# A change to a kernel

A Trainium2 kernel in raw Bass. Each change is traced through the code before it is run; then its result is given, and at the end why.

## The inputs

From the reference program:

~~~python
D_MODEL = 1024
BATCH = 1
SEQ = 512
DEPTH = 1
DEC_BATCH = 8
DEC_SEQ = 4
PAST_LEN = 2048
PAGE_SIZE = 128
D_MIX = D_MODEL
NSA_WIDTH = D_MIX // 2
GM_WIDTH = D_MIX - NSA_WIDTH
HEAD_DIM = 64
N_HEADS = NSA_WIDTH // HEAD_DIM
N_KV = 2
HPG = N_HEADS // N_KV
KV_WIDTH = N_KV * HEAD_DIM
L_BLK = 64
N_SEL = 16
WINDOW = 512
WIN_QBLK = 128
SEL_QBLK = 16
CMP_HIDDEN = 2 * HEAD_DIM
GM_DIM = 64
GM_GROUPS = GM_WIDTH // GM_DIM
CHUNK = 128
N_EGROUPS = 4
EXPERTS_PER_GROUP = 4
N_EXPERTS = N_EGROUPS * EXPERTS_PER_GROUP
TOP_K = 2
EXPERT_HIDDEN = 512
N_PROJ = NSA_WIDTH + 6 * KV_WIDTH + 3 * N_HEADS + 2 * GM_WIDTH
EPS = 1e-6
NEG_INF = -1e30
kernel_name = 'hymba_gmlp_nsa_hmoe_step'
~~~

The reference program's inputs, by name, type and shape:

~~~text
x_prompt: float32 [1, 512, 1024]
x_sample: float32 [8, 4, 1024]
cache_cmp_kv: float32 [1, 160, 128, 2, 2, 64]
cache_sel_kv: float32 [1, 160, 128, 2, 2, 64]
state_win_kv: float32 [1, 8, 512, 2, 2, 64]
page_table: int32 [8, 16]
norm1_g: float32 [1, 1024]
w_in: float32 [1, 1024, 2328]
pe_cmp: float32 [1, 2, 64, 64]
w_cmp1: float32 [1, 2, 4096, 128]
w_cmp2: float32 [1, 2, 128, 64]
gm_ln_g: float32 [1, 8, 64]
gm_ln_b: float32 [1, 8, 64]
w_spatial: float32 [1, 8, 128, 128]
b_spatial: float32 [1, 8, 128]
out_norm_g: float32 [1, 1024]
w_out: float32 [1, 1024, 1024]
norm2_g: float32 [1, 1024]
w_router_group: float32 [1, 1024, 4]
b_router_group: float32 [1, 4]
w_router_expert: float32 [1, 1024, 16]
b_router_expert: float32 [1, 16]
w_gate_e: float32 [1, 16, 1024, 512]
w_up_e: float32 [1, 16, 1024, 512]
w_down_e: float32 [1, 16, 512, 1024]
final_norm_g: float32 [1024]
~~~

## The kernel

This version passes the check below. Parts that the changes do not touch are left out, as marked.

~~~python
from contextlib import ExitStack
import numpy as np
import concourse.bass as bass
from concourse import mybir
F32 = mybir.dt.float32
I32 = mybir.dt.int32
U32 = mybir.dt.uint32
ALU = mybir.AluOpType
ACT = mybir.ActivationFunctionType
AX = mybir.AxisListType.X
P = 128
D = 1024
KD = D // P
SEQ = 512
NB, NT = 8, 4
NS = NB * NT
TOK = SEQ + NS
PT = SEQ // P
TILES = PT + 1
ROWS = [P] * PT + [NS]
# ... lines 21 to 28 left out
W = 512
# ... lines 30 to 63 left out
C_ID, C_ONE, C_TRI, C_IE = 0, 128, 256, 384
# ... lines 65 to 136 left out
def hybrid_layer(nc, t, o):
    scratch_h2 = nc.dram_tensor("h2_rows", (TOK, D), F32, kind="Internal").ap()
    scratch_x3 = nc.dram_tensor("x3_rows", (TOK + CAP, D), F32, kind="Internal").ap()
    with ExitStack() as ctx:
# ... lines 141 to 143 left out
        def sem(name):
            if name not in sems:
                sems[name] = ctx.enter_context(nc.semaphore(name))
            return sems[name]
# ... lines 148 to 152 left out
        kvn = sb("kvn", [P, TILES, W])
        ugr = sb("ugr", [P, TILES * W])
        vnr = sb("vnr", [P, TILES * W])
        tabs = sb("tabs", [P, 4096])
# ... lines 157 to 162 left out
        vcp = sb("vcp", [P, W])
# ... lines 164 to 166 left out
        vec = sb("vec", [P, 3 * KD])
        pages = sb("pages", [1, P], I32)
        small = sb("small", [P, 160])
# ... lines 170 to 184 left out
        pb = [ps[:, i, :] for i in range(8)]
        ident = cst[:, C_ID:C_ID + P]
# ... lines 187 to 202 left out
        lng = tabs[:, 0:512]
        lnb = tabs[:, 512:1024]
        wst = tabs[:, 1024:2048].rearrange("p (g n) -> p g n", g=GM)
        lsq = tabs[:, 2048:2560]
        wss = tabs[0:NS, 2560:2816].rearrange("p (g n) -> p g n", g=GM)
        bst = tabs[:, 2816:2824]
        bss = tabs[0:NS, 2824:2832]
        lst = tabs[:, 2832:2872]
# ... lines 211 to 218 left out
        prob = [tabs[:, 1024 * k:1024 * (k + 1)].rearrange("p (g n) -> p g n", g=G) for k in range(3)]
        pts = [xr[:, 3072 + 1024 * k:4096 + 1024 * k].rearrange("p (g n) -> p g n", g=G) for k in range(2)]
        xc = rt[:, 224:352]
        distance = tabs[:, 3072:3584]
        oT = [tabs[:, 3584:4096], xr[:, 2048:2560]]
        pair_scaled = xr[:, 2560:3072]
# ... lines 225 to 231 stand in the diff
        br = work[:, 2208:2228]
        wrg = work[:, 2240:2496].rearrange("p (c n) -> p c n", c=KD)
        brg = work[:, 2496:2520]
        quarter_sum = work[:, 2520:2544]
# ... lines 236 to 238 left out
        xe = [ugr[:, 1024 * k:1024 * (k + 1)] for k in range(2)]
        xeT = [vnr[:, 1024 * k:1024 * (k + 1)].rearrange("p (c n) -> p c n", c=KD) for k in range(2)]
# ... lines 241 to 257 left out
        up_slots = (ring[:, 5, :], ring[:, 3, :], tabs[:, :])
# ... lines 259 to 284 left out
        gf = [buf[:, PT * W:TILES * W] for buf in (ugr, vnr)]
        pt_quarters = x2[:, PT, 0:256]
        gf_quarters = x2[:, PT, 256:512]
        same_row = x2[:, PT, 512:512 + P]
        four_units = x2[:, PT, 768:768 + NS]
        SQUARED = (0, 1, PT, 2, 3)
        y_last = tabs[:, 1024:2048]
        token_row = work[:, 0:TOK]
        rows_of_last = cst[:, C_SL:C_SL + TOK]
        down_slots = ([ring[:, 0, D * f:D * f + D] for f in range(FE)], [ring[:, 1, D * f:D * f + D] for f in range(FE)],
                      [work[:, D:2 * D], work[:, 2 * D:3 * D], xr[:, SLOT:SLOT + D], cst[:, C_HS:C_HS + D]])
# ... lines 296 to 307 left out
        def after(eng, name, value):
            if not isinstance(value, int) or value > 0:
                eng.wait_ge(sem(name), value)
# ... lines 311 to 365 left out
        ORDER = (0, 1, 2, PT, 3)
        block = ctx.enter_context(nc.Block())
        @block.sync
        def _(sp):
            def load(dst, src, name):
                sp.dma_start(dst, src).then_inc(sem(name), 16)
# ... lines 372 to 376 left out
            load(vec[:, 0:KD], t["g1"], "g1_in")
# ... lines 378 to 384 left out
            load(vec[:, KD:2 * KD], t["gout"], "pe_in")
            load(pe[:, :, :], t["pe"], "pe_in")
            load(w2[:, :, :], t["w2"], "pe_in")
            load(g2w, t["g2"].to_broadcast([32, D]), "pe_in")
# ... lines 389 to 392 left out
            load(lng, t["ln_g"].to_broadcast([P, 512]), "gm_in")
            load(lnb, t["ln_b"].to_broadcast([P, 512]), "gm_in")
            load(tabs[:, 1024:2048], t["ws_t"], "gm_in")
            load(tabs[0:NS, 2560:2816], t["ws_s"], "gm_in")
# ... lines 397 to 427 left out
            def x_rows(i, name):
                load(x2[0:ROWS[i], i, :], t["x"][i * P:i * P + ROWS[i], :], name)
# ... lines 430 to 443 left out
            w_out(0)
            sp.wait_ge(sem("samp_pv"), 2)
            w_out(1)
            sp.wait_ge(sem("attn_done"), 1)
            for i in range(2, TILES):
# ... lines 449 to 455 stand in the diff
                    return t[name][e]
                return t[name][bass.ds(e, 1), :, :].rearrange("o p n -> (o p) n")
            def gate(e, n, par, turn):
                after(sp, "g_mm", n)
                load(ring[:, WG[par], :], slab("w_gate", e), "wg_in%d" % par)
            def gate_in_turn(e, n):
                after(sp, "g_mm", n - 2)
                load(gate_slots[n % 3], slab("w_gate", e), "wg_in%d" % (n % 3))
            def up(e, n, par, turn):
                after(sp, "u_mm", n)
                load(ring[:, WU[par], :], slab("w_up", e), "wu_in%d" % par)
            def up_in_turn(e, n):
# ... lines 468 to 474 left out
                after(sp, "u_mm", {2: 0, 3: 0, 4: 1}.get(n, n - 2))
# ... lines 476 to 483 left out
            def down(e, n, par, turn):
                after(sp, "y_mm", 2 * n)
# ... lines 486 to 488 left out
            for n in range(FIXED):
                load(ring[:, n, :], slab("w_down", n), "wd_in%d" % n)
            sp.wait_ge(sem("osamp_mm"), 1)
            up_in_turn(1, 1)
# ... lines 493 to 499 stand in the diff
            def expert_of(n):
                return sp.value_load(expert_at[0:1, n - FIXED:n - FIXED + 1], min_val=0, max_val=E - 1)
            placed = {FIXED: expert_of(FIXED)}
            sp.wait_ge(sem("xe_in0"), 16)
            gate_in_turn(placed[2], 2)
            sp.wait_ge(sem("logit_mm"), 2 * TILES - 1)
            for k in range(2):
                sp.wait_ge(sem("h2_out%d" % k), 16 * (3 - k))
# ... lines 508 to 512 left out
            def down_in_turn(n):
                after(sp, "y_mm", 2 * n - 4)
                if n == E - 1:
                    for f in range(FE):
                        load(down_slots[n % 3][f], slab("w_down", placed[n])[:, D * f:D * f + D], "wd_last%d" % f)
# ... lines 518 to 521 left out
                for f in range(FE - 1 if n == FIXED else 0, FE):
                    if n == FIXED:
                        sp.wait_ge(sem("u_mm"), 2)
                    load(down_slots[2][f], slab("w_down", placed[n])[:, D * f:D * f + D], "wd_in2")
            for n in range(FIXED + 1, E):
                if n == E - 1:
                    down_in_turn(n - 1)
                if n == FIXED + 2:
# ... lines 530 to 532 left out
                    for f in range(FE - 1):
                        load(down_slots[2][f], slab("w_down", placed[FIXED])[:, D * f:D * f + D], "wd_in2")
# ... lines 535 to 548 left out
            for i in (2, 0, 1, 3):
                load(x2[:, i, :], scratch_x3[i * P:i * P + P, :], "x3_in%d" % i)
            sp.wait_ge(sem("y_mm"), 2 * E - 2)
            load(pt_quarters, scratch_x3[SEQ:TOK, :].rearrange("p (q n) -> q p n", q=4), "vectors_in")
            load(gf_quarters, t["gf"].rearrange("o (q n) -> q o n", q=4).to_broadcast([4, NS, 256]), "vectors_in")
            for i in NORM_ORDER[0:TILES - 2]:
                sp.wait_ge(sem("out_ready"), NORMED[i] + 1)
                sp.dma_start(o[0][i * P:(i + 1) * P, :], x2[:, i, :]).then_inc(sem("stored"), 16)
            i = NORM_ORDER[TILES - 1]
            for n in range(2):
                sp.wait_ge(sem("out_ready"), TILES + n)
                sp.dma_start(o[0][i * P:(i + 1) * P, W * n:W * n + W], x2[:, i, W * n:W * n + W]).then_inc(sem("stored"), 16)
            sp.wait_ge(sem("stored"), 16 * (TILES + 4))
        @block.tensor
        def _(te):
            def mm(out, lhsT, rhs, start=True, stop=True):
                return nc.tensor.matmul(out, lhsT, rhs, start=start, stop=stop)
            def position_bias():
# ... lines 567 to 569 left out
                for k in range(KD):
                    nc.tensor.transpose(pb[7][:, 128 + 32 * k:160 + 32 * k], g2w[:, P * k:P * k + P], ident[0:32, 0:32])
# ... lines 572 to 631 left out
            def turned(n):
                nb, i = divmod(n, TILES)
                rows = ROWS[i]
# ... lines 635 to 639 left out
                for m in range(turn[nb]):
# ... lines 641 to 646 left out
                    ins = nc.tensor.transpose(bank[:, 128 * m:128 * m + rows], src, ident[0:rows, 0:rows])
                ins.then_inc(sem("turned"), 1)
            def small_scores(hf):
# ... lines 650 to 653 left out
                after(te, "samp_o", hf)
# ... lines 655 to 668 left out
            def importance(hf):
# ... lines 670 to 672 left out
                nc.tensor.transpose(pb[STREAM][0:32, 0:128], small[:, 96:128], ident).then_inc(sem("imp_mm"), 1)
            def window_turned(hf):
# ... lines 675 to 679 left out
                nc.tensor.transpose(pb[SMALL][0:32, 0:128], pwin[:, WIN:WINW], ident).then_inc(sem("win_turned"), 1)
# ... lines 681 to 691 left out
            def selected_turned(hf, m):
# ... lines 693 to 698 left out
                if m == 3:
                    nc.tensor.transpose(pb[SMALL][0:32, 0:128], psel[:, PAST:SELW], ident).then_inc(sem("sel_turned"), 1)
# ... lines 701 to 748 left out
            def compressed_turned(c):
                te.wait_ge(sem("pcp_ready"), c + 1)
                nc.tensor.transpose(pb[7][:, 128:256], xc, ident).then_inc(sem("pct_mm"), 1)
# ... lines 752 to 872 left out
            def mix_turn(r):
# ... lines 874 to 884 left out
                ins.then_inc(sem("mix_used"), 1)
            wo = ring[:, 4:6, :].rearrange("p s n -> p (s n)").rearrange("p (k n) -> p k n", k=KD)
            def out_product(r, n):
# ... lines 888 to 894 left out
                if i == PT:
                    for k in range(KD):
                        for q in range(4):
                            ins = mm(pb[5][NS * q:NS * q + NS, 0:256], mixT[r % 2][:, k, 0:NS],
                                     wo[:, k, 256 * q:256 * q + 256], k == 0, k == KD - 1)
                            if k == KD - 1 and q % 2:
                                ins.then_inc(sem("out_mm"), 1)
# ... lines 902 to 910 left out
                ins.then_inc(sem("out_mm"), 1)
# ... lines 912 to 933 left out
            def rows_in_columns(r, h):
                i = ORDER[r]
                rows = ROWS[i]
                te.wait_ge(sem("x2_ready"), 2 * r + h + 1)
                if r == 0:
                    te.wait_ge(sem("osamp_out"), 1)
# ... lines 940 to 945 left out
            def router_parts(r):
# ... lines 947 to 956 left out
                ins.then_inc(sem("logit_mm"), 1)
            def router_sum(r):
# ... lines 959 to 961 left out
                mm(pb[7][0:rows, 256:280], part_logits[r % 2][:, 0:rows], quarter_sum).then_inc(sem("logit_mm"), 1)
# ... lines 963 to 1061 left out
            def gate_up(e, n, par, turn, light_done=None, cap=CAP, in_turn=False):
                te.wait_ge(sem("xt_ready"), 2 * n + 2)
# ... lines 1064 to 1100 left out
            def light_gate_up(n):
                te.wait_ge(sem("xt_ready"), 2 * n + 2)
# ... lines 1103 to 1148 left out
            def middle_gate_up(n):
                te.wait_ge(sem("xt_ready"), 2 * n + 2)
# ... lines 1151 to 1193 left out
            def tiny_gate_up(n):
                te.wait_ge(sem("xt_ready"), 2 * n + 2)
# ... lines 1196 to 1212 left out
            def tiny_turned(n):
# ... lines 1214 to 1216 left out
                nc.tensor.transpose(pb[5 + 2 * (n % 2)][:, 0:P], h_tiny, ident).then_inc(sem("hl_turned"), 1)
# ... lines 1218 to 1320 left out
        def _(act):
# ... lines 1322 to 1342 left out
            def samples_projected(nb, n, bank):
# ... lines 1344 to 1348 left out
                for j in range(4):
                    r = slice(NS * j, NS * j + NS)
                    if nb >= BLK_V:
                        ins = A((vn, ug)[nb - BLK_V][0:NS, PT, P * j:P * j + P], bank[r, 0:P], ACT.Gelu_apprx_tanh,
                                scale=rtok[r, PT:TILES])
# ... lines 1354 to 1360 left out
                    else:
                        keys = min(70 * j + 70, 256) - 70 * j
                        ins = A(kvn[0:NS, PT, 256 + 70 * j:256 + 70 * j + keys], bank[r, 0:keys], ACT.Copy,
                                scale=rtok[r, PT:TILES])
# ... lines 1365 to 1367 left out
            def projected(n):
# ... lines 1369 to 1374 left out
                elif nb >= BLK_V:
                    A((vn, ug)[nb - BLK_V][0:rows, i, :], bank[0:rows, :], ACT.Gelu_apprx_tanh, scale=rtok[0:rows, i:i + 1]).then_inc(sem("proj_out"), 1)
                elif nb == BLK_Q:
                    if i >= 2:
                        act.wait_ge(sem("turned"), i - 1)
                    for g in range(G):
                        ins = A(stg[0:rows, n % 2, :].rearrange("p (h g d) -> p g h d", h=HPG, g=G)[:, g],
                                bank[0:rows, :].rearrange("p (g h d) -> p g h d", h=HPG, g=G)[:, g],
                                ACT.Copy, scale=rsq[0:rows, i:i + 1])
                    ins.then_inc(sem("proj_out"), 1)
                elif nb == BLK_KC:
                    if i == 0:
                        act.wait_ge(sem("turned"), TILES)
                    A(stk[0:rows, i % 4, :], bank[0:rows, 0:256], ACT.Copy, scale=rtok[0:rows, i:i + 1])
                    A(kvn[0:rows, i, 0:256], bank[0:rows, 256:512], ACT.Copy, scale=rtok[0:rows, i:i + 1]).then_inc(sem("proj_out"), 1)
                else:
                    A(kvn[0:rows, i, 256:512], bank[0:rows, 0:256], ACT.Copy, scale=rtok[0:rows, i:i + 1])
                    A(gates[0:rows, i, :], bank[0:rows, 256:280], ACT.Copy, scale=rtok[0:rows, i:i + 1]).then_inc(sem("proj_out"), 1)
            def importance(hf):
                act.wait_ge(sem("imp_mm"), hf + 1)
                nc.scalar.copy(ptc[hf], pb[STREAM][0:32, 0:128]).then_inc(sem("ptc_out"), 1)
            def compressed_weights(hf):
                act.wait_ge(sem("cmp_biased"), hf + 1)
                A(small[:, 96:128], small[:, 96:128], ACT.Exp, scale=-1.0, bias=small[:, 128:129],
                  accum_out=small[:, 131:132]).then_inc(sem("pc_exp"), 1)
            def window_weights(hf):
                act.wait_ge(sem("win_biased"), hf + 1)
                A(pwin, pwin, ACT.Exp, scale=-1.0, bias=small[:, 130:131],
                  accum_out=small[:, 133:134]).then_inc(sem("pw_ready"), 1)
            def window_turned(hf):
                act.wait_ge(sem("win_turned"), hf + 1)
                nc.scalar.copy(pwin[:, 0:WIN], pb[STREAM][:, :])
                nc.scalar.copy(ptcw, pb[SMALL][0:32, 0:128]).then_inc(sem("ptw_out"), 1)
            def selected_weights(hf):
                act.wait_ge(sem("sel_low"), hf + 1)
                A(psel, psel, ACT.Exp, scale=-1.0, bias=small[:, 129:130],
                  accum_out=small[:, 132:133]).then_inc(sem("ps_ready"), 1)
            def selected_turned(hf, m):
                act.wait_ge(sem("sel_turned"), 5 * hf + m + 1)
                nc.scalar.copy(psel[:, 512 * m:512 * m + 512], pb[STREAM][:, :]).then_inc(sem("pts_out"), 1)
                if m == 3:
                    act.wait_ge(sem("sel_turned"), 5 * hf + 5)
                    nc.scalar.copy(ptcs, pb[SMALL][0:32, 0:128]).then_inc(sem("pts_out"), 1)
# ... lines 1418 to 1430 left out
            def compressed_exp(c):
                act.wait_ge(sem("pcx_ready"), c + 1)
                A(xc, xc, ACT.Exp, scale=-1.0).then_inc(sem("pce_ready"), 1)
            def compressed_out(c):
                act.wait_ge(sem("pcv_mm"), c + 1)
                for k in range(2):
                    nc.scalar.copy(ov[:, 2 * c + k, :], pb[7 - k][:, :]).then_inc(sem("pcv_ready"), 1)
            def exponentials(s):
# ... lines 1439 to 1444 left out
                for h in hs:
                    for g in range(G):
# ... lines 1447 to 1449 left out
                        A(v, v, ACT.Exp, scale=-1.0, bias=rt[:, 160 + u % 32:161 + u % 32],
                          accum_out=rt[:, total:total + 1]).then_inc(sem("probs"), 1)
                        u += 1
            def probs_out(s):
# ... lines 1454 to 1458 left out
                nc.scalar.copy(pts[s % 2][:, 0, 0:n], pb[4][:, 0:n]).then_inc(sem("pt_out0"), 1)
            def results_out(pair, s):
                act.wait_ge(sem("pv_mm"), s + 1)
                after(act, "o_turned", pair - 1)
                nc.scalar.copy(oT[pair % 2], pb[6][:, :]).then_inc(sem("oT_ready"), 1)
# ... lines 1464 to 1467 left out
            nc.scalar.copy(vec[:, 2 * KD:3 * KD], pb[7][:, 128:384].rearrange("p (k n) -> p k n", k=KD)[:, :, 0])
            nc.scalar.copy(peb[:, :], pb[7][:, 500:502]).then_inc(sem("peb_ready"), 1)
# ... lines 1470 to 1478 left out
            A(gates[:, :, :], gates[:, :, :], ACT.Exp, scale=-1.0).then_inc(sem("gate_exp"), 1)
# ... lines 1480 to 1491 left out
            for n in range(2):
                ins = nc.scalar.copy(kvn[32 + 32 * n:64 + 32 * n, PT, :], pb[7][32 * n:32 * n + 32, :])
# ... lines 1494 to 1506 left out
            def gated_square(i):
                after(act, "mix_sq", i)
                A(vcp[0:ROWS[i], :], ug[0:ROWS[i], i, :], ACT.Square,
                  accum_out=rt[0:ROWS[i], 362 + i:363 + i]).then_inc(sem("mix_sq"), 1)
            def mix_square(i, junk):
                act.wait_ge(sem("mix_sq"), TILES + ORDER.index(i))
                A(junk, ov[0:ROWS[i], i, :], ACT.Square, accum_out=rt[0:ROWS[i], 367 + i:368 + i]).then_inc(sem("mix_sq"), 1)
# ... lines 1514 to 1516 left out
            def mixed(r):
                rows = ROWS[ORDER[r]]
                act.wait_ge(sem("mix_used"), r + 1)
                if r >= 2:
                    act.wait_ge(sem("out_mm"), 2 * (r - 1))
                for k in range(KD):
                    A(mixT[r % 2][:, k, 0:rows], pb[k // 4][:, P * (k % 4):P * (k % 4) + rows],
                      ACT.Copy, scale=vec[:, KD + k:KD + k + 1]).then_inc(sem("mixT_ready"), 1)
            def square_of(r, n):
                i = ORDER[r]
                act.wait_ge(sem("x2_ready"), 2 * r + n + 1)
                after(act, "x2_sq", 2 * r + n)
                A(work[0:ROWS[i], 2560:3072], x2[0:ROWS[i], i, W * n:W * n + W], ACT.Square,
                  accum_out=small[0:ROWS[i], 16 + 2 * i + n:17 + 2 * i + n]).then_inc(sem("x2_sq"), 1)
            def root_of(r):
                i = ORDER[r]
                act.wait_ge(sem("recip"), 5 + r)
                A(small[:, 48 + i:49 + i], small[:, 48 + i:49 + i], ACT.Sqrt).then_inc(sem("rstd"), 1)
            def normed(r):
# ... lines 1536 to 1544 stand in the diff
                after(act, "logit_mm", 2 * r - 1)
                nc.scalar.copy(h2T[:, 0:4, 0:rows],
                               pb[2][:, :].rearrange("p (k n) -> p k n", k=4)[:, :, 0:rows]).then_inc(sem("x2T_ready"), 1)
            for v in range(LAST + 4):
                if v == 1:
# ... lines 1550 to 1571 left out
            nc.scalar.copy(ov[0:NS, PT, :], pb[3][0:NS, :]).then_inc(sem("osamp_out"), 1)
            act.wait_ge(sem("osamp_out"), 1)
# ... lines 1574 to 1583 left out
            for r in range(1, PT):
                mixed(r + 1)
                columns_out(r - 1)
                normed(r - 1)
                square_of(r, 0)
                square_of(r, 1)
# ... lines 1590 to 1595 stand in the diff
            root_of(4)
            normed(4)
            act.wait_ge(sem("weights_ready"), 1)
            A(rt[:, 284:304], rt[:, 284:304], ACT.Exp).then_inc(sem("rt_exp"), 1)
            A(rt[:, 304:309], rt[:, 304:309], ACT.Exp).then_inc(sem("rt_exp"), 1)
            def rows_out(n):
                par = n % 2
# ... lines 1603 to 1610 stand in the diff
                after(act, "h_ready", n - 1)
                cap = cap_of(n)
                if cap == TINY_CAP:
                    A(sg_tiny, pb[2][:, 0:128], ACT.Silu).then_inc(sem("silu"), 1)
                    return
                if cap == LIGHT_CAP:
                    A(sg_light, pb[2][:, 0:256], ACT.Silu).then_inc(sem("silu"), 1)
                    return
                if cap == MIDDLE_CAP:
                    A(sg_middle, pb[2][:, 0:384], ACT.Silu).then_inc(sem("silu"), 1)
                    return
                A(sg[par][:, :, 0:cap], pb[2][:, :].rearrange("p (f n) -> p f n", f=FE)[:, :, 0:cap], ACT.Silu).then_inc(sem("silu"), 1)
            def y_out(n):
                act.wait_ge(sem("y_mm"), 2 * n + 1)
                if n not in (E - 2, E - 1):
                    after(act, "y_added", 16 * adds_to(n - 1))
                cap = cap_of(n)
                par = n % 2
                if cap == TINY_CAP:
                    for d in range(2):
                        ins = A(ye[par][0:TINY_CAP, 256 * d:256 * d + 256], pb[4 + 2 * par][32 * d:32 * d + TINY_CAP, 0:256],
                                ACT.Copy, scale=slot_w_low[32 * d:32 * d + TINY_CAP, n:n + 1])
                    ins.then_inc(sem("y_out0"), 1)
                    return
                if cap == MIDDLE_CAP:
                    A(ye[par][0:64, 0:512], pb[4 + 2 * par][0:64, :], ACT.Copy, scale=slot_w[0:64, n:n + 1])
                    act.wait_ge(sem("y_mm"), 2 * n + 2)
                    for d in range(2):
                        ins = A(ye[par][64:MIDDLE_CAP, 256 * d:256 * d + 256], pb[5 + 2 * par][32 * d:32 * d + MIDDLE_CAP - 64, 0:256],
                                ACT.Copy, scale=slot_w_rest[32 * d:32 * d + MIDDLE_CAP - 64, n:n + 1])
                    ins.then_inc(sem("y_out0"), 1)
                    return
                A(y_to(n)[:, 0:512], pb[4 + 2 * par][0:cap, :], ACT.Copy, scale=slot_w[0:cap, n:n + 1]).then_inc(sem("y_out0"), 1)
# ... lines 1644 to 1658 left out
            def squares_and_roots():
                A(small[:, 159:160], cst[:, C_ONE:C_ONE + 1], ACT.Sqrt)
                def square(i):
                    if i in (2, 3):
# ... lines 1663 to 1665 left out
                        A(ring[:, 2 + i // 4, D * (i % 4):D * (i % 4) + D].rearrange("p (n w) -> p n w", n=2),
# ... lines 1667 to 1672 left out
                    else:
                        act.wait_ge(sem("x3_summed"), SUMMED[i][1])
                        A(ring[:, 2, D * i:D * i + D], x2[:, i, :], ACT.Square,
                          accum_out=small[:, 2 * i:2 * i + 1]).then_inc(sem("x3_sq"), 1)
                def root(i):
# ... lines 1678 to 1680 left out
                    A(small[:, 32 + i:33 + i], pb[SUM_BANK[0] + 1][:, 0:1] if i == PT else small[:, 2 * i:2 * i + 1], ACT.Sqrt,
                      bias=small[:, 16:17], scale=1.0 / D).then_inc(sem("rstd"), 1)
# ... lines 1683 to 1704 left out
        def _(dve):
# ... lines 1706 to 1716 left out
            for k in range(KD):
                dve.wait_ge(sem("sq_ready"), k + 1)
                V.tensor_scalar(xT[:, k, :], xT[:, k, :], vec[:, k:k + 1], None, ALU.mult).then_inc(sem("xg_ready"), 1)
# ... lines 1720 to 1723 left out
            link(V.tensor_scalar(rtok, pb[6][:, 0:TILES], 1.0 / D, EPS, ALU.mult, ALU.add))
# ... lines 1725 to 1739 left out
            def turned(t):
                nb, i = divmod(t + BLK_Q * TILES, TILES)
                rows = ROWS[i]
                dve.wait_ge(sem("turned"), t + 1)
                bank = pb[4 + t % 2]
                if nb == BLK_Q:
                    ins = V.tensor_tensor(qT[:, :, i * P:i * P + rows],
                                          bank[:, :].rearrange("p (h n) -> p h n", h=HPG)[:, :, 0:rows],
                                          cst[:, C_QF:C_QF + HPG][:, :, None].to_broadcast([P, HPG, rows]), ALU.mult)
# ... lines 1749 to 1760 left out
                if t == TILES - 1:
                    dve.wait_ge(sem("turn_out"), TILES)
                    for g in range(G):
                        ins = V.tensor_tensor(
                            qbd[64 * g:64 * g + 64, :, 16 * g:16 * g + 16].rearrange("p b (h n) -> p b h n", h=HPG),
                            qT[64 * g:64 * g + 64, :, SEQ:TOK].rearrange("p h (b n) -> p b h n", b=NB),
                            cst[64 * g:64 * g + 64, C_QI:C_QI + HPG][:, None, :, None].to_broadcast([64, NB, HPG, NT]), ALU.mult)
# ... lines 1768 to 1930 left out
            def compressed_biased(c):
                dve.wait_ge(sem("pcs_mm"), c + 1)
                link(V.tensor_tensor(xc.rearrange("p (k h n) -> p k h n", k=2, h=H),
                                     pb[7][:, 0:128].rearrange("p (k h n) -> p k h n", k=2, h=H),
                                     cst[:, C_SL:C_SL + H][:, None, :, None].to_broadcast([P, 2, H, PBLK]), ALU.mult))
                link(V.tensor_tensor(xc, xc, cst[:, C_PB + 128 * c:C_PB + 128 * c + 128], ALU.add))
                link(V.tensor_reduce(mx, x3, AX, ALU.min))
                V.tensor_tensor(x3, x3, mx[:, :, None].to_broadcast([P, 2 * H, PBLK]), ALU.subtract
                                ).then_inc(sem("pcx_ready"), 1)
            def compressed_probs(c):
# ... lines 1941 to 1946 left out
                V.tensor_tensor(x3, x3, sm[:, :, None].to_broadcast([P, 2 * H, PBLK]), ALU.mult
# ... lines 1948 to 1951 left out
            def combine(pair):
# ... lines 1953 to 1962 left out
                link(V.tensor_tensor(scaled.rearrange("p (g h d) -> p g h d", g=G, h=HPG),
                                     pb[7][:, :].rearrange("p (h g d) -> p g h d", g=G, h=HPG),
                                     ri.rearrange("p (g h) -> p g h", g=G)[:, :, :, None].to_broadcast([P, G, HPG, HD]),
# ... lines 1966 to 1969 left out
            V.tensor_copy(hrep.rearrange("p (g h n) -> p g h n", g=G, h=HPG),
                          hp[:, 1, :].rearrange("p (g n) -> p g n", g=G)[:, :, None, :].to_broadcast([P, G, HPG, PBLK])
# ... lines 1972 to 1980 left out
            V.tensor_tensor(vcp[:, :].rearrange("p (h d) -> p h d", h=H),
                            small[:, 96:160][:, None, :].to_broadcast([P, H, HD]),
                            cst[:, C_VM:C_VM + H][:, :, None].to_broadcast([P, H, HD]), ALU.mult
# ... lines 1984 to 1997 left out
            def mix_mean(part):
                link(V.tensor_scalar(part, part, 1.0 / W, EPS, ALU.mult, ALU.add))
                V.reciprocal(part, part).then_inc(sem("recip"), 1)
            def mix_scaled(i):
                rows = ROWS[i]
# ... lines 2003 to 2040 left out
            wk = rt[:, 314:324].rearrange("p (i k) -> p i k", k=2)
            prod = rt[:, 324:356].rearrange("p (k e) -> p k e", k=2)
            pos = rt[:, 440:450].rearrange("p (i k) -> p i k", k=2)
            gsum = rt[:, 450:455]
# ... lines 2045 to 2051 stand in the diff
                for a, b, n in ((0, 0, 4), (4, 8, E)):
                    V.tensor_tensor(wrg[:, :, b:b + n], wr[:, :, a:a + n],
                                    vec[:, 2 * KD:3 * KD][:, :, None].to_broadcast([P, KD, n]), ALU.mult)
                    ins = V.tensor_copy(brg[:, b:b + n], br[:, a:a + n])
                link(ins)
# ... lines 2057 to 2059 left out
                dve.wait_ge(sem("iota"), 2)
# ... lines 2061 to 2064 left out
            def residual(r, n):
                i = ORDER[r]
# ... lines 2067 to 2070 left out
                dve.wait_ge(sem("out_mm"), 2 * r + n + 1)
                if i == PT:
                    for q in (2 * n, 2 * n + 1):
                        v = x2[0:NS, PT, 256 * q:256 * q + 256]
                        ins = V.tensor_tensor(v, pb[5][NS * q:NS * q + NS, 0:256], v, ALU.add)
                else:
                    v = x2[:, i, W * n:W * n + W]
                    ins = V.tensor_tensor(v, pb[4 + n][:, :], v, ALU.add)
                ins.then_inc(sem("x2_ready"), 1)
            def norm_of(r):
                i = ORDER[r]
# ... lines 2082 to 2084 left out
                link(V.tensor_scalar(rs, rs, 1.0 / D, EPS, ALU.mult, ALU.add))
                V.reciprocal(rs, rs).then_inc(sem("recip"), 1)
            def columns_out(r):
                rows = ROWS[ORDER[r]]
                dve.wait_ge(sem("x2_turned"), 2 * r + 2)
                after(dve, "logit_mm", 2 * r - 1)
                V.tensor_copy(h2T[:, 4:8, 0:rows],
                              pb[3][:, :].rearrange("p (k n) -> p k n", k=4)[:, :, 0:rows]).then_inc(sem("x2T_ready"), 1)
            def parts_out(r):
                rows = ROWS[ORDER[r]]
                dve.wait_ge(sem("logit_mm"), 2 * r + 1)
                V.tensor_copy(part_logits[r % 2][:, 0:rows], pb[7][:, 0:rows]).then_inc(sem("part_out"), 1)
            def chosen_of(r):
                i = ORDER[r]
                rows = ROWS[i]
                lg = logits[:, 24 * r:24 * r + 24]
                dve.wait_ge(sem("rstd"), 5 + r)
                dve.wait_ge(sem("logit_mm"), 2 * r + 2)
# ... lines 2103 to 2108 left out
                link(V.tensor_tensor(le.rearrange("p (g e) -> p g e", g=4), lg[:, 8:24].rearrange("p (g e) -> p g e", g=4),
                                     mask4[:, :, None].to_broadcast([P, 4, 4]), ALU.add))
# ... lines 2111 to 2125 left out
            def placed(r):
                dve.wait_ge(sem("pos_mm"), r + 1)
                link(V.tensor_tensor(prod, chosen[:, r, :, :],
                                     pb[6][:, None, E * r:E * r + E].to_broadcast([P, 2, E]), ALU.mult))
# ... lines 2130 to 2135 left out
            def slots_of(r):
                rows = ROWS[ORDER[r]]
                V.tensor_tensor(in_slot[0:rows, r, :, 0:CAP], slot_row[0:rows, None, :].to_broadcast([rows, 2, CAP]),
                                pos[0:rows, r, :, None].to_broadcast([rows, 2, CAP]), ALU.is_equal
# ... lines 2140 to 2177 left out
            def tokens_from(found, dst, step):
                cap, cols = found.shape
# ... lines 2180 to 2194 left out
            def experts_weighed():
# ... lines 2196 to 2198 left out
                link(V.tensor_tensor(heavier, count_key[:, None, :].to_broadcast([P, n, n]),
                                     count_key[:, :, None].to_broadcast([P, n, n]), ALU.is_gt))
                link(V.tensor_reduce(rank, heavier, AX, ALU.add))
            def experts_ranked():
                n = E - FIXED
                link(V.tensor_tensor(placing, rank[:, None, :].to_broadcast([P, n, n]),
                                     cst[:, C_SX:C_SX + n][:, :, None].to_broadcast([P, n, n]), ALU.is_equal))
                link(V.tensor_tensor(picked, placing,
                                     cst[:, C_IE + FIXED:C_IE + E][:, None, :].to_broadcast([P, n, n]), ALU.mult))
                link(V.tensor_reduce(in_place, picked, AX, ALU.add))
                V.tensor_copy(expert_at, in_place).then_inc(sem("experts_placed"), 1)
            def in_order(table):
                n = E - FIXED
                link(V.tensor_tensor(picked, placing, table[:, None, FIXED:E].to_broadcast([P, n, n]), ALU.mult))
# ... lines 2213 to 2251 left out
            V.tensor_tensor(slot_of[:, :, :, 1, :], chosen, wk[:, :, :, None].to_broadcast([P, TILES, 2, E]), ALU.mult
                            ).then_inc(sem("weights_ready"), 1)
            def rows_out(n):
                par = n % 2
# ... lines 2256 to 2263 stand in the diff
                dve.wait_ge(sem("silu"), n + 1)
                cap = cap_of(n)
                if cap < CAP:
                    after(dve, "hl_turned", split_before(n if same_kind(n) else n - 1))
                    if cap == TINY_CAP:
                        ins = V.tensor_tensor(h_tiny, sg_tiny, pb[3][:, 0:128], ALU.mult)
                    elif cap == LIGHT_CAP:
# ... lines 2271 to 2275 left out
                after(dve, "y_mm", 2 if n == 1 else 2 * n - 2)
                V.tensor_tensor(he[par][:, :, 0:cap], sg[par][:, :, 0:cap], pb[3][:, :].rearrange("p (f n) -> p f n", f=FE)[:, :, 0:cap], ALU.mult
# ... lines 2278 to 2288 left out
            def y_out(n):
                dve.wait_ge(sem("y_mm"), 2 * n + 2)
                if n not in (E - 2, E - 1):
                    after(dve, "y_added", 16 * adds_to(n - 1))
                cap = cap_of(n)
                par = n % 2
                if cap == TINY_CAP:
# ... lines 2296 to 2300 left out
                if cap == MIDDLE_CAP:
# ... lines 2302 to 2308 left out
                if cap == LIGHT_CAP:
# ... lines 2310 to 2312 left out
                V.tensor_scalar(y_to(n)[:, 512:1024], pb[5 + 2 * par][0:cap, :], slot_w[0:cap, n:n + 1], None, ALU.mult
                                ).then_inc(sem("y_out1"), 1)
            def last_expert_rows():
                dve.wait_ge(sem("iota"), 3)
# ... lines 2317 to 2342 left out
                if b == 0:
                    split_columns(E - 1)
            experts(0)
            more = dve.value_load(ints[0:1, 80:81], min_val=0, max_val=1)
            y_out(E - 1)
            def summed(i, n):
                j = SUMMED[i][n]
                if i == PT:
                    dve.wait_ge(sem("vectors_in"), 16 * (5 + 2))
                elif n == 0:
                    dve.wait_ge(sem("x3_in%d" % i), 16)
                dve.wait_ge(sem("spread_mm"), j)
                bank = pb[SUM_BANK[i] + n]
                if i == PT:
                    ins = V.tensor_tensor(pt_quarters, bank[:, 0:256], pt_quarters, ALU.add)
                else:
                    v = x2[:, i, W * n:W * n + W]
                    ins = V.tensor_tensor(bank if i == 2 else v, bank, v, ALU.add)
                ins.then_inc(sem("x3_summed"), 1)
            def last_norm(i):
# ... lines 2363 to 2365 left out
                if i in (2, 3):
                    for n in range(2):
                        ins = V.scalar_tensor_tensor(out=x2[:, i, W * n:W * n + W], in0=pb[SUM_BANK[i] + n], scalar=rs,
# ... lines 2369 to 2373 left out
                                           op0=ALU.mult, op1=ALU.mult).then_inc(sem("out_ready"), 1)
                else:
                    for n in range(2):
                        v = x2[:, i, W * n:W * n + W]
                        ins = V.scalar_tensor_tensor(out=v, in0=v, scalar=rs, in1=gf[n],
# ... lines 2379 to 2385 stand in the diff
                link(V.tensor_copy(same_row.rearrange("p (q m) -> p q m", q=4), four_units[:, None, :].to_broadcast([P, 4, NS])))
                summed(0, 0)
                summed(0, 1)
                summed(1, 0)
                summed(1, 1)
# ... lines 2391 to 2401 left out
            with dve.Else():
                V.tensor_tensor(over_shift, chosen, caps[:, None, None, :].to_broadcast([P, TILES, 2, E]), ALU.mult
# ... lines 2404 to 2424 left out
        def _(po):
            def store(dst, src, name, n=16):
                po.dma_start(dst, src).then_inc(sem(name), 16)
            nc.gpsimd.iota(ints[:, 20:25], pattern=[[P, TILES]], base=0, channel_multiplier=1).then_inc(sem("iota"), 1)
            cmp_dst = ring[:, 2:4, :].rearrange("p s n -> p (s n)")
            def half_pages(s):
                numbers = page_numbers(po, 32 * s + PAGES)
                after(po, "cmp_mm", 2 * s)
# ... lines 2433 to 2440 left out
            for i in range(TILES):
                po.wait_ge(sem("proj_out"), BLK_KC * TILES + i + 1)
                dst = o[2][i * P:i * P + P] if i < PT else o[3]
                po.dma_start(dst, stk[0:ROWS[i], i % 4, :]).then_inc(sem("kvc_first" if i == 0 else "kvc_out"), 16)
            half_pages(2)
            for i in range(TILES):
                rows = ROWS[i]
# ... lines 2448 to 2465 left out
            nc.gpsimd.tensor_tensor(psel[:, 0:PAST].rearrange("p (b l) -> p b l", b=BLKS),
                                    penalty[:, :, None].to_broadcast([P, BLKS, L]),
                                    cst[:, C_OF:C_OF + L][:, None, :].to_broadcast([P, BLKS, L]), ALU.add
                                    ).then_inc(sem("penalty_spread"), 1)
            po.wait_ge(sem("attn_done"), 1)
            nc.gpsimd.iota(slot_row_i, pattern=[[1, CAP]], base=1, channel_multiplier=0).then_inc(sem("iota"), 1)
            nc.gpsimd.iota(token_row_i, pattern=[[1, TOK]], base=0, channel_multiplier=0).then_inc(sem("iota"), 1)
            def raw_rows_stored(r):
                i = ORDER[r]
# ... lines 2475 to 2506 stand in the diff
                po.wait_ge(sem("h2_out%d" % k), 16 * (3 - k))
            po.wait_ge(sem("slots_ready"), 1)
            last_token = po.to_reg(TOK - 1)
            def gathered(n):
                after(po, "xt_mm", n - 1)
                if n == FIXED:
                    po.wait_ge(sem("slots_ready"), 2)
                cap = cap_of(n)
                po.indirect_dma_start(xe[n % 2][0:cap, :], None, scratch_h2,
                                      bass.IndirectOffsetOnAxis(slot_tokens[0:cap, n:n + 1].bitcast(U32), 0),
                                      bounds_check=last_token, oob_is_err=False).then_inc(sem("xe_in%d" % (n % 2)), 16)
            def added(n):
# ... lines 2519 to 2522 left out
                after(po, "y_added", 16 * adds_to(n))
                cap = cap_of(n)
                po.indirect_dma_start(scratch_x3, bass.IndirectOffsetOnAxis(slot_tokens[0:cap, n:n + 1].bitcast(U32), 0),
                                      ye[n % 2][0:cap, :], None, compute_op=ALU.add, bounds_check=last_token, oob_is_err=False).then_inc(sem("y_added"), 16)
# ... lines 2527 to 2553 left out
def _layouts(inp):
    def a(name):
        return np.asarray(inp[name])
    x = np.concatenate([a("x_prompt")[0], a("x_sample").reshape(NS, D)], 0)
# ... lines 2558 to 2563 left out
    return {
# ... lines 2565 to 2583 left out
        "g2": a("norm2_g")[0].reshape(1, D), "gf": a("final_norm_g").reshape(1, D),
        "w_gate": a("w_gate_e")[0].reshape(E, KD, P, EH).transpose(0, 2, 1, 3).reshape(E, P, SLOT),
        "w_up": a("w_up_e")[0].reshape(E, KD, P, EH).transpose(0, 2, 1, 3).reshape(E, P, SLOT),
        "w_down": a("w_down_e")[0].reshape(E, FE, P, D).transpose(0, 2, 1, 3).reshape(E, P, SLOT),
    }
_OUTS = [(SEQ, D), (NS, D)] + [(SEQ, 256), (NS, 256)] * 3 + [(NS, 512)]
_SHAPES = [(1, SEQ, D), (NB, NT, D)] + [(1, 1, SEQ, 2, G, HD), (1, NB, NT, 2, G, HD)] * 3 + [(1, NB, NT, GM, HD)]
# ... lines 2591 to 2605 left out
~~~

## The check

Each version is built for the chip and then run in the instruction-level simulator with its race detector on. The run must end, and the outputs must be finite and agree with the reference within bounds. A version can fail by a data race, a semaphore race, a deadlock, NaN or inf, wrong values, a read of memory that it has not written, or a refusal by the build. The simulator fills memory that was never written with NaN and refuses most reads of bytes that still belong to an earlier tile.

## Change 1, to the kernel above

~~~diff
--- before.py
+++ after.py
@@ -225,7 +225,7 @@
         pcT = [rt[:, 0:128], oT[0][:, 0:128]]
         mixT = [work[:, 1024 * k:1024 * (k + 1)].rearrange("p (c n) -> p c n", c=KD) for k in range(2)]
         x2 = xr[:, :].rearrange("p (i n) -> p i n", i=TILES)
-        g2 = tabs[:, 0:1024]
+        g2c = vec[:, 2 * KD:3 * KD]
         h2 = [tabs[:, 1024 * (1 + k):1024 * (2 + k)] for k in range(2)]
         h2T = tabs[:, 3072:4096].rearrange("p (c n) -> p c n", c=KD)
         wr = work[:, 2048:2208].rearrange("p (c n) -> p c n", c=KD)
@@ -449,7 +449,6 @@
                 x_rows(i, "x_in1")
             load(wr, t["w_router"], "vectors_in")
             load(br, t["b_router"].to_broadcast([P, 20]), "vectors_in")
-            load(g2, t["g2"].to_broadcast([P, D]), "vectors_in")
             NEAR = 5
             def slab(name, e):
                 if isinstance(e, int):
@@ -493,7 +492,7 @@
             sp.wait_ge(sem("mix_used"), ORDER.index(PT) + 1)
             for n in range(2):
                 load(gf[n], t["gf"][:, W * n:W * n + W].to_broadcast([P, W]), "vectors_in")
-            sp.wait_ge(sem("out_mm"), 2 * TILES)
+            sp.wait_ge(sem("logit_mm"), 2 * PT)
             gate_in_turn(1, 1)
             sp.wait_ge(sem("x2_out"), 16 * (TILES + 1))
             sp.wait_ge(sem("experts_placed"), 1)
@@ -1536,9 +1535,13 @@
                 i = ORDER[r]
                 rows = ROWS[i]
                 act.wait_ge(sem("rstd"), 5 + r)
-                act.wait_ge(sem("h2_ready"), 2 * r + 1)
-                A(h2[r % 2][0:rows, :], h2[r % 2][0:rows, :], ACT.Copy, scale=small[0:rows, 48 + i:49 + i]
+                after(act, "h2_out%d" % (r % 2), 16 * (r // 2))
+                A(h2[r % 2][0:rows, :], x2[0:rows, i, :], ACT.Copy, scale=small[0:rows, 48 + i:49 + i]
                   ).then_inc(sem("h2_ready"), 1)
+            def rows_cleared():
+                act.wait_ge(sem("mix_used"), TILES)
+                for n in range(2):
+                    A(xe[n].rearrange("p (c n) -> p c n", c=KD), ident[:, None, :].to_broadcast([P, KD, P]), ACT.Copy, scale=0.0).then_inc(sem("osamp_out"), 1)
             def columns_out(r):
                 rows = ROWS[ORDER[r]]
                 act.wait_ge(sem("x2_turned"), 2 * r + 1)
@@ -1590,6 +1593,7 @@
                 root_of(r)
             columns_out(3)
             normed(3)
+            rows_cleared()
             square_of(4, 0)
             columns_out(4)
             square_of(4, 1)
@@ -1603,8 +1607,9 @@
                 act.wait_ge(sem("xt_mm"), n + 1)
                 after(act, "u_mm", n - 1)
                 cap = cap_of(n)
-                nc.scalar.copy(xeT[par][:, 0:4, 0:cap], pb[0][:, :].rearrange("p (k n) -> p k n", k=4)[:, :, 0:cap]
-                               ).then_inc(sem("xt_ready"), 1)
+                for c in range(4):
+                    ins = A(xeT[par][:, c, 0:cap], pb[0][:, P * c:P * c + cap], ACT.Copy, scale=g2c[:, c:c + 1])
+                ins.then_inc(sem("xt_ready"), 1)
             def silu(n):
                 par = n % 2
                 act.wait_ge(sem("g_mm"), n + 1)
@@ -2045,7 +2050,7 @@
             second16 = rt[:, 456:472]
             nowhere = work[0:CAP, 2544:2544 + E]
             def routing_prepared():
-                dve.wait_ge(sem("vectors_in"), 48)
+                dve.wait_ge(sem("vectors_in"), 32)
                 link(V.memset(work[:, 2240:2520], 0.0))
                 V.tensor_reduce(quarter_sum, ident.rearrange("p (q c) -> p c q", q=4)[:, 0:24, :], AX, ALU.add)
                 link(V.memset(brg[:, 4:8], -BIG))
@@ -2256,8 +2261,8 @@
                 dve.wait_ge(sem("xt_mm"), n + 1)
                 after(dve, "u_mm", n - 1)
                 cap = cap_of(n)
-                V.tensor_copy(xeT[par][:, 4:8, 0:cap], pb[1][:, :].rearrange("p (k n) -> p k n", k=4)[:, :, 0:cap]
-                              ).then_inc(sem("xt_ready"), 1)
+                V.tensor_tensor(xeT[par][:, 4:8, 0:cap], pb[1][:, :].rearrange("p (k n) -> p k n", k=4)[:, :, 0:cap],
+                                g2c[:, 4:8][:, :, None].to_broadcast([P, 4, cap]), ALU.mult).then_inc(sem("xt_ready"), 1)
             def multiplied(n):
                 par = n % 2
                 dve.wait_ge(sem("u_mm"), n + 1)
@@ -2379,7 +2384,7 @@
                                                      op0=ALU.mult, op1=ALU.mult)
                     ins.then_inc(sem("out_ready"), 1)
             def sums_and_norms():
-                dve.wait_ge(sem("vectors_in"), 80)
+                dve.wait_ge(sem("vectors_in"), 64)
                 link(V.memset(small[:, 0:16], 1.0))
                 link(V.memset(small[:, 16:17], EPS))
                 link(V.tensor_reduce(four_units, ident.rearrange("p (q m) -> p m q", q=4), AX, ALU.add))
@@ -2475,32 +2480,17 @@
                 rows = ROWS[i]
                 po.wait_ge(sem("x2_ready"), 2 * r + 2)
                 po.dma_start(scratch_x3[i * P:i * P + rows, :], x2[0:rows, i, :]).then_inc(sem("x2_out"), 16)
-            def times_vector(r):
-                i = ORDER[r]
-                rows = ROWS[i]
-                after(po, "h2_out%d" % (r % 2), 16 * (r // 2))
-                for n in range(2):
-                    po.wait_ge(sem("x2_ready"), 2 * r + n + 1)
-                    ins = nc.gpsimd.tensor_tensor(h2[r % 2][0:rows, W * n:W * n + W], x2[0:rows, i, W * n:W * n + W],
-                                                  g2[0:rows, W * n:W * n + W], ALU.mult)
-                ins.then_inc(sem("h2_ready"), 1)
             def rows_stored(r):
                 i = ORDER[r]
                 rows = ROWS[i]
-                po.wait_ge(sem("h2_ready"), 2 * r + 2)
+                po.wait_ge(sem("h2_ready"), r + 1)
                 po.dma_start(scratch_h2[i * P:i * P + rows, :], h2[r % 2][0:rows, :]
                              ).then_inc(sem("h2_out%d" % (r % 2)), 16)
-            po.wait_ge(sem("vectors_in"), 48)
             for r in range(PT):
-                times_vector(r)
                 raw_rows_stored(r)
                 rows_stored(r)
-            po.wait_ge(sem("mix_used"), TILES)
-            for k in range(2):
-                nc.gpsimd.memset(xe[k], 0.0).then_inc(sem("iota"), 1)
-            po.wait_ge(sem("iota"), 5)
+            po.wait_ge(sem("osamp_out"), 3)
             po.dma_start(scratch_x3[TOK:TOK + CAP, :], xe[0][0:CAP, :]).then_inc(sem("x2_out"), 16)
-            times_vector(PT)
             rows_stored(PT)
             raw_rows_stored(PT)
             for k in range(2):
~~~

### Trace

1. The diff, hunk by hunk.
 - `g2 = tabs[:, 0:1024]` goes; `g2c = vec[:, 2 * KD:3 * KD]`, shape [128, 8], comes.
 - The `g2` load, with its +16 on `vectors_in`, goes.
 - SP waits for `logit_mm` 8 instead of `out_mm` 10 before `gate_in_turn(1, 1)`.
 - ACT `normed` reads `x2`, writes `h2[r % 2]`, and waits on `h2_out`.
 - `rows_cleared` is added on ACT (writes `xe`, two increments of `osamp_out`) and called after `normed(3)`.
 - ACT `rows_out` becomes four scaled copies from `pb[0]`.
 - `routing_prepared` waits for 32 instead of 48 on `vectors_in`.
 - DVE `rows_out` multiplies `pb[1]` by `g2c`.
 - `sums_and_norms` waits for 64 instead of 80.
 - Pool loses `times_vector`, its memsets and its waits; `h2_ready` is now counted once per tile.

2. `g2c`: who writes it first? ACT does, with `nc.scalar.copy(vec[:, 2 * KD:3 * KD], pb[7]...)`, followed by the `peb_ready` increment. The source is eight transposes of `g2w[:, P * k:P * k + P]`, so column k on partition p holds g2[128k + p]. `xeT[:, c, :]` holds model columns 128c + p on partition p. ACT uses columns 0 to 3, DVE 4 to 7, matching banks `pb[0]` and `pb[1]`. DVE already reads these bytes in `routing_prepared` for `wrg`. The index is right.

3. Is g2 lost or applied twice? Router weights take g2 through `wrg`, over raw transposed `x2`. The stored `h2` rows are now x2 times rstd, and the gathered rows take g2 at `xeT`. That is one factor on each path.

4. Operand legality in `rows_out`. ACT reads `pb[0][:, P * c:P * c + cap]` with a [128, 1] scale. DVE `tensor_tensor` has one PSUM input, `pb[1]`, and one SBUF input; the Trainium skill on PSUM allows a single PSUM tensor input for VectorE. The ACT increment sits on the fourth copy, and the skill calls the ScalarE queue strict FIFO. `xt_ready` still gains two per expert, matching the `2 * n + 2` waits.

5. `normed(r)`: is `x2` written before ACT reads it? `square_of` waits for `x2_ready` 2r+1 and 2r+2. DVE then produces `recip` 5+r, and `root_of` raises `rstd`, on which `normed` waits. The source is complete and the scale is fresh.

6. `normed(r)`: may it overwrite a slot that a store still reads? r=0 and r=1 use fresh slots; r=2 waits for `h2_out0` 16, r=3 for `h2_out1` 16, r=4 for `h2_out0` 32. Pool's `rows_stored(r)` waits for `h2_ready` r+1, so 1 to 5. The store of r=2 needs `normed(2)`, which needs only the store of r=0. There is no cycle, and no DMA from that slot is outstanding at the write.

7. The earlier contents of `tabs[:, 1024:3072]` include `prob`. The ACT write follows `x2_ready`, which follows the output product over mixed attention results, so it follows the attention phase. Later use of `tabs` as `up_slots[2]` has SP waits of 48 on `h2_out0` and 32 on `h2_out1` printed: three stores and two stores. Those totals are unchanged.

8. `rows_cleared`: `xe[0]` and `xe[1]` are `ugr[:, 0:2048]`; `gf[0]` is `ugr[:, 2048:2560]`, disjoint. It waits for `mix_used` 5, which `mixed(4)` has already required in the loop at r=3, so the PE reads of these columns are over and ACT cannot stall there. Identity times 0.0 gives zeros, and both operands are [128, 8, 128].

9. `osamp_out` reaches 1 at the copy of the sample rows, then 2 and 3. The waits at 1 are met by the first ACT increment, in ACT order. Pool waits for 3 before storing `xe[0][0:CAP]` and before any gather. The removed `iota` increments were the fourth and fifth; the printed waits on `iota` by DVE are 2 and 3, and three `iota` instructions remain.

10. `gate_in_turn(1, 1)`: does `logit_mm` 8 cover what `out_mm` 10 covered? 8 is `router_sum(3)`. Whether PE issues `out_product(4, ...)` before it, and which bytes `gate_slots[1]` names, stands in lines left out. This stays undecided and carries no verdict.

11. `vectors_in`, counted in full. The printed loads before the change: `wr`, `br`, `g2` give 48; two `gf[n]` loads give 80; `pt_quarters` and `gf_quarters` give 112. The old constants 48 and 80 agree with that list. After the change: `wr`, `br` give 32; the two `gf` halves give 64; the two late loads give 96. The edited waits 32 and 64 fit the first two stages.

12. Is there a third consumer? `summed` reads: `if i == PT: dve.wait_ge(sem("vectors_in"), 16 * (5 + 2))`. That is 112 and does not appear in the diff. Five early loads plus two late ones was exact before; now there are four early plus two late, with a maximum of 96. Could another load supply 16? The printed loads that use the name are these six, each executed once, and the old 48 and 80 leave no room for an unprinted early one. The expression 5 + 2 itself names the former total.

13. Is `summed(PT, ...)` reached? The body has its own branch for PT, and `root` takes the PT sum from a PSUM bank at `pb[SUM_BANK[0] + 1]`. `sp.wait_ge(sem("stored"), 16 * (TILES + 4))` counts outputs of all tiles, so the last norm of the sample rows must run. The call itself stands in lines left out of `sums_and_norms`, after the printed sums of tiles 0 and 1. DVE there waits for 112 while SP has already issued its last `vectors_in` load, so nothing raises the count above 96. `x3_summed` then never reaches the value that the PT square needs, the PT output is never ready, and the final stores stay unissued.

14. Weighing. The riskiest unseen item is step 10, only a possible race behind hidden lines. Steps 2 to 9 close. The count in step 12 fails on every schedule: DVE waits for 112 on a semaphore whose printed increments end at 96. The forecast is a hang near the end of the run.

Verdict before the run: it deadlocks (chance of passing: 4 in 100).

### Result

The version deadlocked.

~~~text
DeadlockException: Deadlock detected!
simulate(): machine quiescent with 7 timeline(s) still parked — deadlock:
  The program has branches, so an instruction said to be still to come may never run.
  Core 0: DVE is stuck at I-10053 (EventSemaphore, just before kernel.py:2362): vectors_in (Sem120) is 96 and must be >= 112. Everything found on this core that adds to it has run; SP I-2544 (DMACopy, kernel.py:371) is the last in program order.
  Core 0: PL is stuck at I-13360 (EventSemaphore): barrier_Pool_Activation_PE_DVE_SP_gather (Sem96) is 0 and must be >= 4. SP I-13357 (Drain, just after kernel.py:559) would add 1, but comes 6 instructions after I-2546, where SP is stuck; 3 more instructions would add to it.
  Core 0: PE is stuck at I-6176 (EventSemaphore, just before kernel.py:564): x3_summed (Sem229) is 4 and must be >= 5. DVE I-10054 (TensorTensor, kernel.py:2362) would add 1, but comes 1 instruction after I-10053, where DVE is stuck; 7 more instructions would add to it.
  Core 0: ACT is stuck at I-7803 (Activation, kernel.py:1676): x3_summed (Sem229) is 4 and must be >= 5. DVE I-10054 (TensorTensor, kernel.py:2362) would add 1, but comes 1 instruction after I-10053, where DVE is stuck; 7 more instructions would add to it.
  Core 0: SP is stuck at I-2546 (DMACopy, kernel.py:555): out_ready (Sem153) is 0 and must be >= 1. DVE I-10059 (TensorScalarPtr, kernel.py:2383) would add 1, but comes 4 instructions after I-10053, where DVE is stuck; 11 more instructions would add to it.
~~~

## Trying a fix

Steps 12 and 13 found this fault: DVE I-10053, before kernel.py:2362, is the wait 16 * (5 + 2) = 112 in summed, and vectors_in ends at 96 after SP I-2544. The PE, ACT, SP and Pool lines follow from it. The repair must count four early loads and two late ones.

~~~diff
--- before.py
+++ after.py
@@ -2354,5 +2354,5 @@
                 j = SUMMED[i][n]
                 if i == PT:
-                    dve.wait_ge(sem("vectors_in"), 16 * (5 + 2))
+                    dve.wait_ge(sem("vectors_in"), 16 * (4 + 2))
                 elif n == 0:
                     dve.wait_ge(sem("x3_in%d" % i), 16)
~~~

The wait becomes 96, exactly the six loads' total, so it passes only after both late loads have landed. The early waits of 32 and 64 already fit. No storage or instruction is added. The run went through the experts to the final sums with no race reported, which weighs against step 10. What remains is the final sums, norms and stores, and the comparison of values. Chance of passing: 88 in 100.

The patched version passed the check.

The run confirms that 96 is reachable and that the values agree; the patched version was not run on a chip. The patch cures the fault: the wait covers all six loads again, with no added order and no part of the change given up. The run as a whole does not prove each other hunk alone, among them the wait for `logit_mm` 8 before `gate_in_turn(1, 1)`. The printed lines show no other place to mend.

## Why change 1 failed

The rule comes from the code's arithmetic: a wait for at least a count cannot ask for more than the increments that ever reach its semaphore. Before the change the load of `g2` was one of five early ones, and without its 16 the count of 112 in `summed` is out of reach. A chip would hang as well (not run): the Trainium skill's page on debugging hangs lists unsatisfiable semaphore waits as a cause.

The trace in hindsight. The forecast before the run was right. Step 12 decided it, by counting the loads left on the name against a wait that the diff does not touch, and step 13 followed the stall to the unissued stores; both hold.

Step 13 inferred the call of the sample-row sum, whose line is left out; the message, with DVE stuck at the wait inside that call, confirms that it is reached. Step 8's claim that PE had finished with the columns rests partly on left-out lines of `mix_turn`. Step 10 left open whether `logit_mm` 8 covers the old `out_mm` 10. The patched version keeps that wait and passed, which settles the doubt for the simulated run but not for a chip.

To carry over. When a change removes an increment of a semaphore, here a DMA's, recount every wait on that semaphore, including those in helper functions far away whose threshold is written as a sum such as `16 * (5 + 2)`.
